# A change to a kernel

A Trainium2 kernel in raw Bass for eight cores. Each change is traced through the code before it is run; then its result is given, and at the end why.

## The reference

~~~python
import jax, jax.numpy as jnp
from jax import lax
import numpy as np
D_MODEL = 2048
BATCH = 4
SEQ = 2048
DEPTH = 1
CHUNK = 64
PLE_DIM = 256
EPS = 1e-6
MIX_A = D_MODEL // 2
CONV_GROUPS = 8
CONV_WIDTH = 3
MIX_B = D_MODEL // 2
GLA_HEADS = 4
GLA_DK_TOTAL = MIX_B // 2
GLA_DK = GLA_DK_TOTAL // GLA_HEADS
GLA_DV = MIX_B // GLA_HEADS
GLA_GATE_RANK = 16
GLA_TAU = 16.0
D_FF = ((8 * D_MODEL // 3 + 255) // 256) * 256
IN_SPLITS = (MIX_A, MIX_A, MIX_A,
             GLA_DK_TOTAL, GLA_DK_TOTAL, MIX_B, MIX_B, GLA_GATE_RANK,
             D_MODEL, D_MODEL)
IN_COLS = sum(IN_SPLITS)
kernel_name = "hybrid_shortconv_gla_gated_merge_block"
def rms_norm(x, gain):
    xf = x.astype(jnp.float32)
    y = xf * lax.rsqrt(jnp.mean(xf * xf, axis=-1, keepdims=True) + EPS)
    return (y * gain.astype(jnp.float32)).astype(x.dtype)
def short_conv_branch(u_x, u_b, u_c, conv_w, w_out):
    u = u_c * u_x
    y = lax.conv_general_dilated(
        u, conv_w[:, None, :].astype(u.dtype), window_strides=(1,),
        padding=[(CONV_WIDTH - 1, 0)],
        dimension_numbers=('NWC', 'WIO', 'NWC'),
        feature_group_count=MIX_A)
    return (u_b * y) @ w_out
def gla_branch(q, k, v, og, a_lr, w_alpha_up, b_alpha_up, head_gain, w_out):
    out_dtype = v.dtype
    bsz, seq = q.shape[0], q.shape[1]
    n = seq // CHUNK
    f32 = jnp.float32
    z = a_lr.astype(f32) @ w_alpha_up.astype(f32) + b_alpha_up.astype(f32)
    log_a = jax.nn.log_sigmoid(z) / GLA_TAU
    shp_k = (bsz, n, CHUNK, GLA_HEADS, GLA_DK)
    q = q.astype(f32).reshape(shp_k) * (GLA_DK ** -0.5)
    k = k.astype(f32).reshape(shp_k)
    v = v.astype(f32).reshape(bsz, n, CHUNK, GLA_HEADS, GLA_DV)
    b = jnp.cumsum(log_a.reshape(shp_k), axis=2)
    b_last = b[:, :, -1:]
    mid = b[:, :, CHUNK // 2:CHUNK // 2 + 1]
    a_fwd = jnp.einsum('bnthd,bnshd->bnhts', q * jnp.exp(b - mid), k * jnp.exp(mid - b))
    a_rev = jnp.einsum('bnthd,bnshd->bnhts', q * jnp.exp(mid - b), k * jnp.exp(b - mid))
    lower = jnp.tril(jnp.ones((CHUNK, CHUNK), dtype=bool))
    att = jnp.where(lower, a_fwd, a_rev)
    o_intra = jnp.einsum('bnhts,bnshv->bnthv', att, v)
    u_c = jnp.einsum('bnshd,bnshv->bnhdv', k * jnp.exp(b_last - b), v)
    decay = jnp.exp(b_last[:, :, 0])
    def step(state, inp):
        dec, upd = inp
        return dec[..., None] * state + upd, state
    s0 = jnp.zeros((bsz, GLA_HEADS, GLA_DK, GLA_DV), f32)
    _, s_in = lax.scan(step, s0, (jnp.moveaxis(decay, 1, 0), jnp.moveaxis(u_c, 1, 0)))
    s_in = jnp.moveaxis(s_in, 0, 1)
    o_inter = jnp.einsum('bnthd,bnhdv->bnthv', q * jnp.exp(b), s_in)
    o = (o_intra + o_inter).reshape(bsz, seq, GLA_HEADS, GLA_DV)
    o = o * lax.rsqrt(jnp.mean(o * o, axis=-1, keepdims=True) + EPS) * head_gain.astype(f32)
    o = o.reshape(bsz, seq, MIX_B) * jax.nn.silu(og.astype(f32))
    return o.astype(out_dtype) @ w_out
def setup_inputs(seed: int = 0) -> dict:
    key = jax.random.key(seed)
    ks = jax.random.split(key, 24)
    f32 = jnp.float32
    def nrm(k, shape, scale):
        return jax.random.normal(k, shape, f32) * scale
    def gain(k, dim):
        return 1.0 + 0.05 * jax.random.normal(k, (DEPTH, dim), f32)
    return {
        "x": nrm(ks[0], (BATCH, SEQ, D_MODEL), 1.0),
        "p": nrm(ks[1], (DEPTH, BATCH, SEQ, PLE_DIM), 1.0),
        "w_in": nrm(ks[2], (DEPTH, D_MODEL, IN_COLS), D_MODEL ** -0.5),
        "conv_w": nrm(ks[3], (DEPTH, CONV_WIDTH, MIX_A), CONV_WIDTH ** -0.5),
        "w_a_out": nrm(ks[4], (DEPTH, MIX_A, D_MODEL), MIX_A ** -0.5),
        "w_alpha_up": nrm(ks[5], (DEPTH, GLA_GATE_RANK, GLA_DK_TOTAL), GLA_GATE_RANK ** -0.5),
        "b_alpha_up": nrm(ks[6], (DEPTH, GLA_DK_TOTAL), 0.1),
        "gla_head_gain": gain(ks[7], GLA_DV),
        "w_b_out": nrm(ks[8], (DEPTH, MIX_B, D_MODEL), MIX_B ** -0.5),
        "w_mix_out": nrm(ks[9], (DEPTH, D_MODEL, D_MODEL), D_MODEL ** -0.5),
        "g_pre_mix": gain(ks[10], D_MODEL),
        "g_post_mix": gain(ks[11], D_MODEL),
        "g_pre_ffn": gain(ks[12], D_MODEL),
        "g_post_ffn": gain(ks[13], D_MODEL),
        "w_ff_gate": nrm(ks[14], (DEPTH, D_MODEL, D_FF), D_MODEL ** -0.5),
        "w_ff_up": nrm(ks[15], (DEPTH, D_MODEL, D_FF), D_MODEL ** -0.5),
        "w_ff_down": nrm(ks[16], (DEPTH, D_FF, D_MODEL), D_FF ** -0.5),
        "g_pre_ple": gain(ks[17], D_MODEL),
        "g_post_ple": gain(ks[18], D_MODEL),
        "w_ple_gate": nrm(ks[19], (DEPTH, D_MODEL, D_MODEL), D_MODEL ** -0.5),
        "w_ple_proj": nrm(ks[20], (DEPTH, PLE_DIM, D_MODEL), PLE_DIM ** -0.5),
    }
def reference(x, p, w_in, conv_w, w_a_out, w_alpha_up, b_alpha_up, gla_head_gain,
              w_b_out, w_mix_out, g_pre_mix, g_post_mix, g_pre_ffn, g_post_ffn,
              w_ff_gate, w_ff_up, w_ff_down, g_pre_ple, g_post_ple,
              w_ple_gate, w_ple_proj):
    split_idx = [int(c) for c in np.cumsum(IN_SPLITS)[:-1]]
    for i in range(DEPTH):
        h = rms_norm(x, g_pre_mix[i])
        proj = h @ w_in[i]
        (a_x, a_b, a_c, q, k, v, og, a_lr, gate_a, gate_b) = jnp.split(proj, split_idx, axis=-1)
        y_a = short_conv_branch(a_x, a_b, a_c, conv_w[i], w_a_out[i])
        y_b = gla_branch(q, k, v, og, a_lr, w_alpha_up[i], b_alpha_up[i],
                         gla_head_gain[i], w_b_out[i])
        mix = jax.nn.sigmoid(gate_a) * y_a + jax.nn.sigmoid(gate_b) * y_b
        x = x + rms_norm(mix @ w_mix_out[i], g_post_mix[i])
        h = rms_norm(x, g_pre_ffn[i])
        f = (jax.nn.silu(h @ w_ff_gate[i]) * (h @ w_ff_up[i])) @ w_ff_down[i]
        x = x + rms_norm(f, g_post_ffn[i])
        h = rms_norm(x, g_pre_ple[i])
        e = jax.nn.sigmoid(h @ w_ple_gate[i]) * (p[i] @ w_ple_proj[i])
        x = x + rms_norm(e, g_post_ple[i])
    return x
~~~

## The kernel

This version passes the check below. Parts that the changes do not touch are left out, as marked.

~~~python
import numpy as np
from contextlib import ExitStack
import ml_dtypes
import concourse.bass as bass
import concourse.mybir as mybir
from concourse.bass_utils import run_bass_kernel_spmd
F32 = mybir.dt.float32
BF16 = mybir.dt.bfloat16
AF = mybir.ActivationFunctionType
ALU = mybir.AluOpType
D = 2048
DFF = 5632
# ... lines 13 to 15 left out
QSCALE = 128 ** -0.5
TAU = 1.0 / 16.0
# ... lines 18 to 22 left out
class Buf:
    __slots__ = ("name", "w", "r", "base")
    def __init__(self, name, base=None):
        self.name = name
        self.w = {}
        self.r = {}
        self.base = dict(base) if base else {}
# ... lines 30 to 34 left out
class Eng:
    def __init__(self, name, sem):
        self.name = name
        self.sem = sem
        self.count = 0
        self.waited = {}
        self.prog = []
class Prog:
    def __init__(self, nc):
        self.nc = nc
        self.semcount = {}
        self.engs = {
            "pe": Eng("pe", "c_pe"),
            "act": Eng("act", "c_act"),
            "dve": Eng("dve", "c_dve"),
            "sp": Eng("sp", None),
            "pool": Eng("pool", None),
        }
        self.semnames = ["c_pe", "c_act", "c_dve"]
# ... lines 54 to 62 left out
    def _needs(self, E, reads, writes, partw):
# ... lines 64 to 74 left out
        for s, v in need.items():
            if E.name == "pe" and s == "c_pe":
                continue
            if E.waited.get(s, 0) < v:
                waits.append((s, v))
# ... lines 80 to 91 left out
    def emit(self, en, fn, reads=(), writes=(), partw=(), inc=True):
        E = self.engs[en]
        reads, writes, partw = self._flat(reads), self._flat(writes), self._flat(partw)
        if en != "pe":
            bank_r = [b for b in reads if b.name.startswith("bank")]
            if bank_r:
                reads = [b for b in reads if not b.name.startswith("bank")]
                writes = list(writes) + bank_r
        waits = self._needs(E, reads, writes, partw)
        if inc:
            E.count += 1
            ev = (E.sem, E.count)
            incs = [(E.sem, 1)]
        else:
            assert en == "pe"
            ev = (E.sem, E.count + 1)
            incs = []
        E.prog.append((waits, fn, incs))
        self._mark(ev, reads, writes, partw)
    def dma(self, en, sem, fn, reads=(), writes=(), partw=()):
        E = self.engs[en]
        if sem not in self.semcount:
            self.semcount[sem] = 0
            self.semnames.append(sem)
        reads, writes, partw = self._flat(reads), self._flat(writes), self._flat(partw)
# ... lines 117 to 119 left out
        E.prog.append((waits, fn, [(sem, 16)]))
        self._mark(ev, reads, writes, partw)
    def final_wait(self, en, sems):
        E = self.engs[en]
        waits = [(s, self.semcount[s]) for s in sems if self.semcount.get(s, 0) > 0]
        E.prog.append((waits, None, []))
# ... lines 126 to 147 left out
class Region:
    def __init__(self, lo, hi, ap, base):
        self.lo, self.hi, self.ap, self.base = lo, hi, ap, base
        self.bufs = []
# ... lines 152 to 155 left out
class Mem:
    def __init__(self, nc, nbytes):
        self.t = nc.alloc_sbuf_tensor("arena", [128, nbytes // 4], F32)
        self.free = [(0, nbytes)]
        self.past = []
# ... lines 161 to 172 left out
    def take(self, nbytes, dt=F32, pat=None, top=False, **kw):
        need = (nbytes + 63) // 64 * 64
        holes = sorted(self.free, reverse=top)
        for a, b in holes:
            if b - a >= need:
                lo = b - need if top else a
                self.free.remove((a, b))
                if lo > a:
                    self.free.append((a, lo))
                if lo + need < b:
                    self.free.append((lo + need, b))
                return Region(lo, lo + need, self.view(lo, nbytes, dt, pat, **kw), self.events(lo, lo + need))
        raise AssertionError(f"no room for {nbytes}: {sorted(self.free)}")
# ... lines 186 to 193 left out
    def drop(self, *regions):
        for r in regions:
            self.past.append((r.lo, r.hi, r.bufs))
            self.free.append((r.lo, r.hi))
        merged = []
        for a, b in sorted(self.free):
            if merged and merged[-1][1] == a:
                merged[-1] = (merged[-1][0], b)
            else:
                merged.append((a, b))
        self.free = merged
def build_program():
    nc = bass.Bass("TRN2", target_bir_lowering=False)
    P = Prog(nc)
# ... lines 208 to 216 left out
    w_v = din("w_v", [2, 128, 8192])
    w_og = din("w_og", [2, 128, 8192])
# ... lines 219 to 225 left out
    convw_d = din("convw", [128, 24])
    waug_d = din("waug", [33, 512])
    hg_d = din("hg", [1, 256])
    ident_d = din("ident", [128, 128], BF16)
    mfr_d = din("mfr", [128, 256], BF16)
    cm_d = din("cm", [128, 512])
    out_d = nc.dram_tensor("out", [NTOK, D], F32, kind="ExternalOutput").ap()
    x1_d = nc.dram_tensor("x1s", [NTOK, D], F32, kind="Internal").ap()
    M = Mem(nc, 212800)
    banks = [nc.alloc_psum_tensor(f"bank{i}", [128, 512], F32) for i in range(8)]
    bankbufs = [Buf(f"bank{i}") for i in range(8)]
    class Banks:
        def __init__(self, which):
            self.which = which
            self.n = 0
        def next(self):
            i = self.which[self.n % len(self.which)]
# ... lines 243 to 250 stand in the diff
    gcol = const(192, F32, "p (a b) -> p a b", a=3)
    convw = const(96, F32, "p (a b) -> p a b", a=8)
    ones = const(64, F32)
    stats = const(8 * 4 * 4, F32, "p (a b) -> p a b", a=8)
    ssqp = const(8 * 4 * 4, F32, "p (a b) -> p a b", a=8)
    hstat = const(8 * 4 * 4, F32, "p (a b) -> p a b", a=8)
    nbt = const(64, F32)
    rpost = const(64, F32)
    uh = const(64, F32)
    hTh = const(16 * 2 * 2, BF16, "p (k t) -> p k t", k=16)
    ring_lo = M.take(RING).lo
    B0 = ring_lo + RING
    gla_r = M.take(1024 + 2048 + 2048 + 512)
    hgb, waug, cmask = [M.view(gla_r.lo + a, b, F32) for a, b in ((0, 1024), (1024, 2048), (3072, 2048))]
    mfr = M.view(gla_r.lo + 5120, 512, BF16, "p (a b) -> p a b", a=2)
    cb = gla_r.buf("consts")
# ... lines 267 to 269 left out
    hstb = [Buf(f"hst{i}") for i in range(8)]
# ... lines 271 to 276 left out
    def wload(src):
        n = src.shape[-1]
        nbytes = (n * 2 + 63) // 64 * 64
        if ring["at"] + nbytes > RING:
            ring["at"] = 0
        lo, hi = ring["at"], ring["at"] + nbytes
        ring["at"] = hi
        base = {}
        kept = []
        for a, b, x in ring["live"]:
            if a < hi and lo < b:
                merge(base, x.all_events())
            else:
                kept.append((a, b, x))
        buf = Buf("w", base)
        ring["live"] = kept + [(lo, hi, buf)]
        flat = M.view(ring_lo + lo, n * 2, BF16)
        j = ring["n"] % len(wsems)
        ring["n"] += 1
        P.dma("pool", f"w{j}", lambda e: e.dma_start(out=flat, in_=src, max_dma_last_dim=8192), writes=[buf, wsems[j]])
        return flat, buf
    def wfixed(region, name, src):
        b = region.buf(name)
        P.dma("pool", f"wf_{name}", lambda e: e.dma_start(out=region.ap, in_=src, max_dma_last_dim=8192), writes=[b])
        return b
    def k3(flat, k):
        return flat.rearrange("p (k c) -> p k c", k=k)
    def act(out, in_, func, reads, writes=(), partw=(), **kw):
        P.emit("act", lambda e: e.activation(out=out, in_=in_, func=func, **kw), reads=reads, writes=writes, partw=partw)
    def tt(out, in0, in1, op, reads, writes=(), partw=()):
        P.emit("dve", lambda e: e.tensor_tensor(out=out, in0=in0, in1=in1, op=op), reads=reads, writes=writes, partw=partw)
    def stt(out, in0, scalar, in1, op0, op1, reads, writes=(), partw=()):
        P.emit("dve", lambda e: e.scalar_tensor_tensor(out=out, in0=in0, scalar=scalar, in1=in1, op0=op0, op1=op1), reads=reads, writes=writes, partw=partw)
    def mm(out_ap, bb, pairs, reads, first=True, start=True, stop=True):
        n = len(pairs)
        for j, (l, r) in enumerate(pairs):
            P.emit("pe", lambda e, l=l, r=r, j=j: e.matmul(out_ap, lhsT=l, rhs=r, start=(start and j == 0), stop=(stop and j == n - 1)),
                   reads=reads if j == 0 else (), writes=[bb] if (j == 0 and first) else (),
                   partw=[bb] if (j == 0 and not first) else (), inc=(j == n - 1))
    def transposes(bk, bb, ins, reads):
        ptv = bk[:, :].bitcast(BF16)
        n = len(ins)
        for j, a in enumerate(ins):
            P.emit("pe", lambda e, j=j, a=a: e.transpose(out=ptv[:, j * 128:(j + 1) * 128], in_=a, identity=ident),
                   reads=list(reads) + [cb] if j == 0 else (), writes=[bb] if j == 0 else (), inc=(j == n - 1))
        return ptv
    def rstd_ops(st, sb, n):
        act(st[:, 1:2], st[:, 0:1], AF.Ln, [sb], [sb], scale=1.0 / n, bias=EPS)
        act(st[:, 2:3], st[:, 1:2], AF.Exp, [sb], [sb], scale=-0.5)
    for dst, src in [(ident, ident_d), (gcol, gcol_d.rearrange("p (a b) -> p a b", a=3)),
                     (mfr, mfr_d.rearrange("p (a b) -> p a b", a=2)),
                     (convw, convw_d.rearrange("p (a b) -> p a b", a=8)),
                     (waug[0:33, :], waug_d), (cmask, cm_d)]:
        P.dma("sp", "ldc", lambda e, d=dst, s=src: e.dma_start(out=d, in_=s), partw=[cb])
# ... lines 331 to 333 left out
    class Stage:
        def __init__(self, name, n, nbytes, dt):
            self.regs = [M.take(nbytes, dt) for _ in range(n)]
            self.bufs = [r.buf(f"{name}{j}") for j, r in enumerate(self.regs)]
            self.name = name
            self.n = 0
        def next(self):
            j = self.n % len(self.regs)
            self.n += 1
            return j, self.regs[j].ap, self.bufs[j]
        def drop(self):
            M.drop(*self.regs)
    def load_tile(stage, src, row, reads=()):
# ... lines 347 to 357 left out
        for half in range(2):
# ... lines 359 to 363 left out
        for ptv, bb, half in tps:
# ... lines 365 to 399 left out
    for n, i in enumerate(order):
        nxt = order[n + 1] if n < 7 else None
# ... lines 402 to 412 left out
    def alr(half, hTx, hTxb):
        ts = slice(half * 512, (half + 1) * 512)
        bk, bb = dense.next()
        mm(bk[0:16, :], bb, [(wal[:, k, :], hTx[:, k, ts]) for k in range(16)], [walb, hTxb[half * 4:half * 4 + 4]])
        act(aug[0:16, ts], bk[0:16, :], AF.Copy, [bb], [augb[half]])
    def softplus(half, h, pool, sp, spb):
        bk, bb = pool.next()
        mm(bk[:, :], bb, [(waug[0:33, h * 128:(h + 1) * 128], aug[0:33, half * 512:(half + 1) * 512])], [augb[half], cb])
        act(sp, bk[:, :], AF.Exp, [bb], [spb], scale=-1.0)
        act(sp, sp, AF.Ln, [spb], [spb], bias=1.0)
    def scan(out, data0, data1, reads, writes):
        P.emit("dve", lambda e: e.tensor_tensor_scan(out=out, data0=data0, data1=data1, initial=0.0, op0=ALU.mult, op1=ALU.add),
               reads=reads, writes=writes)
# ... lines 426 to 429 left out
    def prefix_half(half, n0, between):
        alr(half, hTp, hTpb)
        def decay(h):
            sp, spb = ep_r[h % 2].ap, epb[h % 2]
            C, Cb = ep_r[2 + h % 4].ap, epb[2 + h % 4]
# ... lines 435 to 439 left out
            else:
                P.emit("dve", lambda e: e.tensor_scalar(out=nb_, in0=C[:, 511:512], scalar1=-TAU, scalar2=nb_, op0=ALU.mult, op1=ALU.add), reads=[Cb, nbb[h]], writes=[nbb[h]])
            act(C, C, AF.Exp, [Cb, nbb[h]], [Cb], scale=TAU, bias=nb_)
        def flip(h):
            bk, bb = little.next()
            kdT = kdT_r[h % 2].ap
            ptv = transposes(bk, bb, [kdT[:, i * 128:(i + 1) * 128] for i in range(4)], [kdTb[h % 2]])
            act(kdp[:, half * 4:half * 4 + 4, h * 128:(h + 1) * 128], ptv[:, 0:512].rearrange("p (i t) -> p i t", i=4), AF.Copy,
# ... lines 448 to 450 left out
        for h in range(4):
            bk, bb = dense.next()
            mm(bk[:, :], bb, [(wk[:, k, h * 128:(h + 1) * 128], hTp[:, k, half * 512:(half + 1) * 512]) for k in range(16)],
# ... lines 454 to 456 left out
            tt(kdT_r[h % 2].ap, bk[:, :], ep_r[2 + h % 4].ap, ALU.mult, [bb, epb[2 + h % 4]], [kdTb[h % 2]])
# ... lines 458 to 461 left out
    def between_b(h):
# ... lines 463 to 470 left out
        norm_ev(norm_tp(little, xnp[i].ap, xnpb[i]), 0, hTp[:, :, i * 128:(i + 1) * 128], hTpb[i])
    prefix_half(1, 4, between_b)
    P.emit("dve", lambda e: e.tensor_copy(out=hTh, in_=hTp[:, :, 1022:1024]), reads=[hTpb[7]], writes=[hThb])
# ... lines 474 to 477 left out
    def o_prep(i):
        _, xn, xnb = xn_own.next()
# ... lines 480 to 489 left out
    GT_r = M.take(16384, BF16, "p (c d) -> p c d", c=16)
    GT = GT_r.ap
    GTb = GT_r.buf("GT")
    o_prep(0)
    for c in range(16):
        bk, bb = dense.next()
        mm(bk[:, :], bb, [(xnp[i].ap[:, c * 128:(c + 1) * 128], kdp[:, i, :]) for i in order],
           [[xnpb[i] for i in order], [kdpb[i] for i in order]])
        act(GT[:, c, :], bk[:, :], AF.Copy, [bb], partw=[GTb], scale=gcol[:, 0, c:c + 1])
        if c % 2 == 1:
# ... lines 500 to 502 left out
            norm_ev(norm_tp(little, *own[i][1]), 0, hT[:, :, i * 128:(i + 1) * 128], hTb[i])
            if i + 3 < 8:
                o_load(i + 3)
    M.drop(*xnp, kdp_r, *ep_r, *kdT_r)
    xn_own.drop()
    xst.drop()
    wq_r = M.take(16384, BF16)
    wqb = wfixed(wq_r, "wq", w_q)
    wq = k3(wq_r.ap, 16)
    S_r = M.take(4096, F32, "p (h v) -> p h v", h=4)
    S = S_r.ap
    Sb = [S_r.buf(f"S{h}") for h in range(4)]
    ubT_r = M.take_at(B0 + 122880, 16384, BF16, "p (k t) -> p k t", k=8)
    ubT = ubT_r.ap
    ubTb = ubT_r.buf("ubT")
    kd_r = [M.take(2048, BF16, "p (i c) -> p i c", i=4) for _ in range(2)]
    kdb = [[r.buf(f"kd{j}{h}") for h in range(2)] for j, r in enumerate(kd_r)]
    v_r = [M.take(4096, BF16, "p (i c) -> p i c", i=4) for _ in range(2)]
# ... lines 521 to 527 stand in the diff
    kT_r = [M.take(1024, BF16) for _ in range(2)]
    kTb = [r.buf(f"kT{j}") for j, r in enumerate(kT_r)]
    sbf_r = [M.take(512, BF16) for _ in range(6)]
    sbfb = [r.buf(f"sbf{j}") for j, r in enumerate(sbf_r)]
    ubt_r = [M.take(1024, BF16) for _ in range(4)]
# ... lines 533 to 591 stand in the diff
            _, Ek, Er, Ef = [r.ap for r in E_r]
            tt(kT_r[hh].ap, bk[:, :], Ek, ALU.mult, [bb, Eb_[1]], [kTb[hh]])
            tt(kf, bk[:, :], Er, ALU.mult, [bb, Eb_[2]], [bb_[2]])
            tt(kr, bk[:, :], Ef, ALU.mult, [bb, Eb_[3]], [bb_[3]])
        def k_flip(self, hh):
            bk, bb = little.next()
            ptv = transposes(bk, bb, [kT_r[hh].ap[:, i * 128:(i + 1) * 128] for i in range(4)], [kTb[hh]])
            act(kd_r[self.j].ap[:, :, hh * 128:(hh + 1) * 128], ptv[:, 0:512].rearrange("p (i t) -> p i t", i=4), AF.Copy,
                [bb], [kdb[self.j][hh]])
        def v_block(self, i):
            bk, bb = dense.next()
            c0 = self.half * 512 + i * 128
            wv, wvb = self.wv
            mm(bk[:, :], bb, [(hT[:, k, c0:c0 + 128], wv[:, k, :]) for k in range(16)], [wvb, self.hb[i]])
            act(v_r[self.j].ap[:, i, :], bk[:, :], AF.Copy, [bb], [vb[self.j][i]])
        def og_block(self, i):
            bk, bb = dense.next()
            c0 = self.half * 512 + i * 128
            wo, wob = self.wo
            sg = SO_r[i].ap
            mm(bk[:, :], bb, [(hT[:, k, c0:c0 + 128], wo[:, k, :]) for k in range(16)], [wob, self.hb[i]])
# ... lines 613 to 661 stand in the diff
            bk, bb = little.next()
# ... lines 663 to 725 stand in the diff
    uab = ua_r.buf("ua")
    ux_r = [M.take(2048, F32) for _ in range(2)]
    uxb = [r.buf(f"ux{j}") for j, r in enumerate(ux_r)]
    u_r = [M.take(514 * 4, F32) for _ in range(2)]
    ub_ = [r.buf(f"u{j}") for j, r in enumerate(u_r)]
    y_r = [M.take(2048, F32) for _ in range(2)]
    yb = [r.buf(f"y{j}") for j, r in enumerate(y_r)]
    hal_r = M.take(64, F32)
    halb = hal_r.buf("hal")
    for cc in range(8):
        flat, wb = wload(w_conv[cc])
        wx, wbb, wc = [k3(flat[:, j * 2048:(j + 1) * 2048], 16) for j in range(3)]
        for half in range(2):
            ts = slice(half * 512, (half + 1) * 512)
            hb = hTb[half * 4:half * 4 + 4]
            q = half
            u, y, ux = u_r[q].ap, y_r[q].ap, ux_r[q].ap
            bkx, bbx = dense.next()
            mm(bkx[:, :], bbx, [(wx[:, k, :], hT[:, k, ts]) for k in range(16)], [wb, hb])
            act(ux, bkx[:, :], AF.Copy, [bbx], [uxb[q]])
            run_small()
            if half == 0:
                bkh, bbh = little.next()
                mm(bkh[:, 0:2], bbh, [(wx[:, k, :], hTh[:, k, :]) for k in range(16)], [wb, hThb])
                mm(bkh[:, 2:4], bbh, [(wc[:, k, :], hTh[:, k, :]) for k in range(16)], [wb, hThb], first=False)
                act(hal_r.ap[:, 0:2], bkh[:, 0:2], AF.Copy, [bbh], [halb])
                tt(u[:, 0:2], bkh[:, 2:4], hal_r.ap[:, 0:2], ALU.mult, [bbh, halb], [ub_[q]])
            else:
                P.emit("dve", lambda e, u=u, o=u_r[0].ap: e.tensor_copy(out=u[:, 0:2], in_=o[:, 512:514]), reads=[ub_[0]], writes=[ub_[q]])
            bkc, bbc = dense.next()
            mm(bkc[:, :], bbc, [(wc[:, k, :], hT[:, k, ts]) for k in range(16)], [wb, hb])
            tt(u[:, 2:514], bkc[:, :], ux, ALU.mult, [bbc, uxb[q]], partw=[ub_[q]])
            run_small()
            bkb, bbb = dense.next()
            mm(bkb[:, :], bbb, [(wbb[:, k, :], hT[:, k, ts]) for k in range(16)], [wb, hb])
            P.emit("dve", lambda e, u=u, y=y, cc=cc: e.tensor_scalar(out=y, in0=u[:, 0:512], scalar1=convw[:, cc, 0:1], scalar2=None, op0=ALU.mult),
                   reads=[ub_[q], cb], writes=[yb[q]])
            for j in (1, 2):
# ... lines 764 to 771 stand in the diff
    mixT = mix_r.ap
    mixb = [mix_r.buf("mix0"), mix_r.buf("mix1")]
    sga_r = [M.take(2048, F32) for _ in range(2)]
    sgab = [r.buf(f"sga{j}") for j, r in enumerate(sga_r)]
    sgc_r = [M.take(2048, F32) for _ in range(2)]
    sgcb = [r.buf(f"sgc{j}") for j, r in enumerate(sgc_r)]
    for dc in range(16):
        flat, wb = wload(w_gate[dc])
        wa = k3(flat[:, 0:1024], 8)
        wga = k3(flat[:, 1024:3072], 16)
        wbo = k3(flat[:, 3072:4096], 8)
        wgb = k3(flat[:, 4096:6144], 16)
        for half in range(2):
            ts = slice(half * 512, (half + 1) * 512)
            hb = hTb[half * 4:half * 4 + 4]
            sga, sgc = sga_r[half].ap, sgc_r[half].ap
            bga, bbga = every.next()
            mm(bga[:, :], bbga, [(wga[:, k, :], hT[:, k, ts]) for k in range(16)], [wb, hb])
            act(sga, bga[:, :], AF.Sigmoid, [bbga], [sgab[half]])
            bgb, bbgb = every.next()
            mm(bgb[:, :], bbgb, [(wgb[:, k, :], hT[:, k, ts]) for k in range(16)], [wb, hb])
            act(sgc, bgb[:, :], AF.Sigmoid, [bbgb], [sgcb[half]])
            bya, bbya = every.next()
            mm(bya[:, :], bbya, [(wa[:, k, :], ua[:, k, ts]) for k in range(8)], [wb, uab])
            tt(sga, bya[:, :], sga, ALU.mult, [bbya, sgab[half]], [sgab[half]])
            byb, bbyb = every.next()
            mm(byb[:, :], bbyb, [(wbo[:, k, :], ubT[:, k, ts]) for k in range(8)], [wb, ubTb])
            tt(sgc, byb[:, :], sgc, ALU.mult, [bbyb, sgcb[half]], [sgcb[half]])
            tt(mixT[:, dc, ts], sga, sgc, ALU.add, [sgab[half], sgcb[half]], partw=[mixb[half]])
    M.drop(hT_r, ua_r, ubT_r, *sga_r, *sgc_r)
    def at(lo, nbytes, dt=F32, pat=None, **kw):
# ... lines 803 to 813 left out
    gbs_b = [r.buf(f"gbs{j}") for j, r in enumerate(gbs_r)]
    def gain(j, cbk):
        ap, b = gbs_r[cbk].ap, gbs_b[cbk]
        P.dma("sp", f"ldg{cbk}", lambda e: e.dma_start(out=ap, in_=gpost_d[j, cbk * 512:(cbk + 1) * 512].partition_broadcast(128)), writes=[b])
    x1b = [Buf(f"x1d{i}") for i in range(8)]
    class Post:
        def __init__(self, parts, whole, spill, gi, hTn, hTnb, xn, xnb, pool, after_add):
            self.parts, self.whole, self.spill = parts, whole, spill
            self.gi, self.hTn, self.hTnb, self.xn, self.xnb = gi, hTn, hTnb, xn, xnb
            self.pool, self.after_add = pool, after_add
        def one(self, j):
            if j < 8:
                st = stats[:, j, :]
                P.emit("dve", lambda e: e.reduce_sum(out=st[:, 0:1], in_=ssqp[:, j, :], axis=mybir.AxisListType.X), reads=[ssqpb[j]], writes=[stb[j]])
                act(st[:, 1:2], st[:, 0:1], AF.Ln, [stb[j]], [stb[j]], scale=1.0 / D, bias=EPS)
                act(rpost[:, j:j + 1], st[:, 1:2], AF.Exp, [stb[j]], [rpostb[j]], scale=-0.5)
            if 1 <= j <= 8:
                i = j - 1
                t, tb = self.whole(i)
                xn, xnb = self.xn[i % 2], self.xnb[i % 2]
                norm_stat(i, t, tb, xn, xnb)
                act(xn[:, 0:1024], t[:, 0:1024], AF.Copy, [tb, stb[i]], [xnb], scale=stats[:, i, 2:3])
        def two(self, j):
            if 2 <= j <= 9:
                i = j - 2
                norm_ev(norm_tp(self.pool, self.xn[i % 2], self.xnb[i % 2]), self.gi, self.hTn[i], self.hTnb[i])
            if j < 8:
                for out, m, x, rds, wr in self.parts(j):
                    stt(out, m, rpost[:, j:j + 1], x, ALU.mult, ALU.add, [rpostb[j]] + rds, wr)
                if self.spill is not None:
                    done, doneb = self.whole(j)
                    P.dma("sp", f"spill{j}", lambda e: e.dma_start(out=self.spill[j * 128:(j + 1) * 128, :], in_=done), reads=[doneb], writes=[x1b[j]])
                self.after_add(j)
            if 1 <= j <= 8:
                u, ub = self.whole(j - 1)
                xn, xnb = self.xn[(j - 1) % 2], self.xnb[(j - 1) % 2]
                P.emit("dve", lambda e: e.tensor_scalar(out=xn[:, 1024:2048], in0=u[:, 1024:2048], scalar1=stats[:, j - 1, 2:3], scalar2=None, op0=ALU.mult),
                       reads=[ub, stb[j - 1]], partw=[xnb])
# ... lines 852 to 884 left out
    for cbk, tiles in ((0, range(8)), (1, range(8)), (2, range(4)), (3, range(4)), (2, range(4, 8)), (3, range(4, 8))):
        if cbk not in mixw:
            flat, wb = wload(w_mix[cbk])
            mixw[cbk] = (k3(flat, 16), wb)
        wv_, wb = mixw[cbk]
# ... lines 890 to 911 left out
    def ff_up(w, wb, fc, half, between=None):
        wg, wu = k3(w[:, 0:2048], 16), k3(w[:, 2048:4096], 16)
        ts = slice(half * 512, (half + 1) * 512)
# ... lines 915 to 922 left out
        bu, bbu = every.next()
# ... lines 924 to 927 left out
    first = []
# ... lines 929 to 949 left out
        bk, bb = every.next()
        ptv = transposes(bk, bb, [pbf[j].ap[:, 0:128], pbf[j].ap[:, 128:256]], [pbfb[j]])
        act(pT[:, :, i * 128:(i + 1) * 128], ptv[:, 0:256].rearrange("p (k t) -> p k t", k=2), AF.Copy, [bb], partw=[pTb])
    for fc in range(4, 44):
        w, wb = wload(w_ffu[fc])
        for half in range(2):
# ... lines 956 to 970 left out
    def down(cbk, part, i, bk, bb):
        wv_, wb = fdw[(cbk, part)]
        mm(bk[:, :], bb, [(hid[part * 11 + k][:, i * 128:(i + 1) * 128], wv_[:, k, :]) for k in range(11)],
           [wb, hidb[part * 11][i // 4], hidb[part * 11 + 10][i // 4]], first=(part == 0), start=(part == 0), stop=(part == 3))
    def fd_load(cbk, part):
        flat, wb = wload(w_fd[cbk][:, part * 5632:(part + 1) * 5632])
# ... lines 977 to 1049 left out
    def ple_part(s, c0, c1):
        flat, wb = wload(w_ple[s][:, c0 * 512:c1 * 512])
# ... lines 1052 to 1058 left out
    def ple_mm(i, s):
        ts = slice(i * 128, (i + 1) * 128)
# ... lines 1061 to 1063 left out
        for cols, wb in ple[s]:
# ... lines 1065 to 1080 left out
    def ple_front(i, s, table):
        bp, bbp, bg, bbg = ple_mm(i, s)
        sg, sb_ = sgs[len(done) % len(sgs)]
# ... lines 1084 to 1086 left out
    def ple_back(n):
        i, s, sg, sb_ = done[n]
        act(jk, sg, AF.Square, [sb_], [jkb], [ssqpb[i]], accum_out=ssqp[:, i, s:s + 1])
# ... lines 1090 to 1100 left out
    def finish(i, c0, c1):
        r = stats[:, i, 2:3]
        _, _, sg, sb_ = done[24 + i]
# ... lines 1104 to 1147 left out
    for c0, c1 in ((0, 768), (768, 1536), (1536, 2048)):
        finish(7, c0, c1)
        store(7, c0, c1)
    P.final_wait("sp", [f"stx{i}" for i in range(8)])
# ... lines 1152 to 1163 left out
def make_in_maps(inputs):
# ... lines 1165 to 1179 left out
    blk = lambda m, c0, nc_: m[:, c0:c0 + nc_].reshape(-1, 128, nc_).transpose(1, 0, 2).reshape(128, -1)
    cat = lambda *parts: np.concatenate(parts, axis=1)
    pack = lambda blocks: np.ascontiguousarray(np.stack(blocks, axis=0))
    one = lambda a: np.ascontiguousarray(a)
# ... lines 1184 to 1200 left out
        b, half = c // 2, c % 2
# ... lines 1202 to 1213 left out
        b, half = c // 2, c % 2
        out[b, half * NTOK:(half + 1) * NTOK] = np.asarray(res.results[c]["out"], dtype=np.float32)
    return out
~~~

## The check

Each version is built for the chip and then run in the instruction-level simulator with its race detector on. The run must end, and the outputs must be finite and agree with the reference within bounds. A version can fail by a data race, a semaphore race, a deadlock, NaN or inf, wrong values, a read of memory that it has not written, or a refusal by the build. The simulator fills memory that was never written with NaN and refuses most reads of bytes that still belong to an earlier tile. The race detector takes semaphore waits and drains, with what follows from them, as order. Queue order serves between TensorE's matmuls and transposes, except in the row-tile case below; on another engine it does not order a compute instruction's write after an earlier compute instruction's read, whatever the distance. It also counts as data races, when nothing orders them, two engines on one PSUM bank and 32-partition quadrant, reads included; two matmuls from different row tiles of one tiling mode into one bank and quadrant; and two Pool instructions in which different Q7 cores both read or both write the same 16 partitions, the cores being counted from each operand's start partition. A wait on an engine's compute instruction covers its earlier compute instructions. Most reads of SBUF or PSUM bytes last written under another tensor's name are refused, padding included.

## Change 1, to the kernel above

~~~diff
--- before.py
+++ after.py
@@ -243,8 +243,8 @@
             self.n += 1
             return banks[i], bankbufs[i]
     every = Banks(list(range(8)))
-    dense = Banks([0, 1, 2, 3])
-    little = Banks([4, 5, 6, 7])
+    dense = Banks([0, 1, 2])
+    little = Banks([3, 4, 5, 6, 7])
     def const(nbytes, dt=F32, pat=None, **kw):
         return M.take(nbytes, dt, pat, **kw).ap
     ident = const(256, BF16)
@@ -521,7 +521,7 @@
     vb = [[r.buf(f"v{j}{i}") for i in range(4)] for j, r in enumerate(v_r)]
     SO_r = [M.take(2048, F32) for _ in range(4)]
     SOb = [r.buf(f"so{j}") for j, r in enumerate(SO_r)]
-    QK_r = [[M.take(1024, BF16) for _ in range(6)] for _ in range(3)]
+    QK_r = [[M.take(1024, BF16) for _ in range(5)] for _ in range(4)]
     QKb = [[r.buf(f"qk{j}{n}") for n, r in enumerate(rs)] for j, rs in enumerate(QK_r)]
     E_r = [M.take(2048, F32) for _ in range(4)]
     Eb_ = [r.buf(f"E{j}") for j, r in enumerate(E_r)]
@@ -533,59 +533,68 @@
     ubtb = [r.buf(f"ubt{j}") for j, r in enumerate(ubt_r)]
     atm_r = [M.take(512, BF16, "p (a b) -> p a b", a=2) for _ in range(2)]
     atmb = [r.buf(f"atm{j}") for j, r in enumerate(atm_r)]
-    atT_r = [M.take(256, BF16) for _ in range(2)]
+    atT_r = [M.take(256, BF16) for _ in range(3)]
     atTb = [r.buf(f"atT{j}") for j, r in enumerate(atT_r)]
     on_r = M.take(1024, F32)
     onb = on_r.buf("on")
     jk_r = M.take(512, BF16)
     jkb = jk_r.buf("jk")
-    for j in range(3):
-        for n in (4, 5):
-            P.emit("dve", lambda e, a=QK_r[j][n].ap: e.memset(a, 0.0), writes=[QKb[j][n]])
     alr(0, hT, hTb)
     alr(1, hT, hTb)
     def chunks(a):
         return a.rearrange("p (c t) -> p c t", c=8)
-    def eprep(half, h):
-        (C, K_, R_, F_), (Cb, Kb, Rb, Fb) = [r.ap for r in E_r], Eb_
-        softplus(half, h, little, K_, Kb)
-        scan(C, cmask, K_, [cb, Kb], [Cb])
-        Cv = chunks(C)
-        tt(chunks(R_), Cv, Cv[:, :, 32:33].to_broadcast([128, 8, 64]), ALU.subtract, [Cb], [Rb])
-        tt(chunks(K_), Cv, Cv[:, :, 63:64].to_broadcast([128, 8, 64]), ALU.subtract, [Cb], [Kb])
-        act(F_, R_, AF.Exp, [Rb], [Fb], scale=-TAU)
-        act(R_, R_, AF.Exp, [Rb], [Rb], scale=TAU)
-        act(K_, K_, AF.Exp, [Kb], [Kb], scale=TAU)
-        act(C, C, AF.Exp, [Cb], [Cb], scale=-TAU)
+    class Decay:
+        def __init__(self, n, hh):
+            pair, self.half = n // 2, n % 2
+            self.h = pair * 2 + hh
+            j = dec_n["n"] % 4
+            dec_n["n"] += 1
+            self.out, self.outb = dec_r[j].ap[:, 0:8], dec_bufs[j]
+            dec_of[(pair, self.half, hh)], decs[(pair, self.half, hh)] = self.out, self.outb
+        def one(self):
+            softplus(self.half, self.h, little, E_r[1].ap, Eb_[1])
+        def two(self):
+            (C, K_, R_, _), (Cb, Kb, Rb, _) = [r.ap for r in E_r], Eb_
+            scan(C, cmask, K_, [cb, Kb], [Cb])
+            Cv = chunks(C)
+            tt(chunks(R_), Cv, Cv[:, :, 32:33].to_broadcast([128, 8, 64]), ALU.subtract, [Cb], [Rb])
+            tt(chunks(K_), Cv, Cv[:, :, 63:64].to_broadcast([128, 8, 64]), ALU.subtract, [Cb], [Kb])
+        def three(self):
+            (C, K_, R_, F_), (Cb, Kb, Rb, Fb) = [r.ap for r in E_r], Eb_
+            act(F_, R_, AF.Exp, [Rb], [Fb], scale=-TAU)
+            act(R_, R_, AF.Exp, [Rb], [Rb], scale=TAU)
+            act(K_, K_, AF.Exp, [Kb], [Kb], scale=TAU)
+            act(C, C, AF.Exp, [Cb], [Cb], scale=-TAU)
+        def four(self):
+            P.emit("dve", lambda e: e.tensor_copy(out=self.out, in_=chunks(E_r[0].ap)[:, :, 63]), reads=[Eb_[0]], writes=[self.outb])
     qk_n = {"n": 0}
     sbf_n = {"n": 0}
     class Step:
         def __init__(self, n):
-            self.pair, self.half = n // 2, n % 2
+            self.n, self.pair, self.half = n, n // 2, n % 2
             self.j = n % 2
             self.sets = {}
             self.sb = {}
+            self.ob = {}
             self.ts = slice(self.half * 512, (self.half + 1) * 512)
             self.hb = hTb[self.half * 4:self.half * 4 + 4]
         def q_block(self, hh):
             h = self.pair * 2 + hh
-            s_ = qk_n["n"] % 3
+            s_ = qk_n["n"] % 4
             qk_n["n"] += 1
             self.sets[hh] = s_
-            qf, qr, _, _, qA, qB = [r.ap for r in QK_r[s_]]
+            qf, qr, _, _, qe = [r.ap for r in QK_r[s_]]
             bb_ = QKb[s_]
             bk, bb = dense.next()
             mm(bk[:, :], bb, [(wq[:, k, h * 128:(h + 1) * 128], hT[:, k, self.ts]) for k in range(16)], [wqb, self.hb])
             Eb, _, Er, Ef = [r.ap for r in E_r]
             stt(qf, bk[:, :], QSCALE, Ef, ALU.mult, ALU.mult, [bb, Eb_[3]], [bb_[0]])
             stt(qr, bk[:, :], QSCALE, Er, ALU.mult, ALU.mult, [bb, Eb_[2]], [bb_[1]])
-            for par, o, n in ((0, qA, 4), (1, qB, 5)):
-                sel = lambda a, par=par: a.rearrange("p (i a t) -> p i a t", i=4, a=2)[:, :, par, :]
-                stt(sel(o), sel(bk[:, :]), QSCALE, sel(Eb), ALU.mult, ALU.mult, [bb, Eb_[0]], [bb_[n]])
+            stt(qe, bk[:, :], QSCALE, Eb, ALU.mult, ALU.mult, [bb, Eb_[0]], [bb_[4]])
         def k_block(self, hh):
             h = self.pair * 2 + hh
             s_ = self.sets[hh]
-            _, _, kf, kr, _, _ = [r.ap for r in QK_r[s_]]
+            _, _, kf, kr, _ = [r.ap for r in QK_r[s_]]
             bb_ = QKb[s_]
             bk, bb = dense.next()
             mm(bk[:, :], bb, [(wk[:, k, h * 128:(h + 1) * 128], hT[:, k, self.ts]) for k in range(16)], [wkb, self.hb])
@@ -613,49 +622,54 @@
             act(sg, bk[:, :], AF.Exp, [bb], [SOb[i]], scale=-1.0)
             act(sg, sg, AF.Ln, [SOb[i]], [SOb[i]], bias=1.0)
             act(sg, sg, AF.Exp, [SOb[i]], [SOb[i]], scale=-1.0)
-            tt(sg, bk[:, :], sg, ALU.mult, [bb, SOb[i]], [SOb[i]])
+            after(slot["n"] + 1, lambda: tt(sg, bk[:, :], sg, ALU.mult, [bb, SOb[i]], [SOb[i]]))
         def near(self, hh, i):
             h = self.pair * 2 + hh
             s_ = self.sets[hh]
-            qf, qr, kf, kr, _, _ = [r.ap for r in QK_r[s_]]
+            qf, qr, kf, kr, _ = [r.ap for r in QK_r[s_]]
             qkb = QKb[s_]
             ts = slice(i * 128, (i + 1) * 128)
-            a_ = i % 2
+            a_, t_ = i % 2, self.unit(hh, i) % 3
             bk, bb = little.next()
             mm(bk[:, 0:128], bb, [(kf[:, ts], qf[:, ts])], [qkb[2], qkb[0]])
             mm(bk[:, 128:256], bb, [(kr[:, ts], qr[:, ts])], [qkb[3], qkb[1]], first=False)
-            us = []
-            for hf in range(2):
-                bu, bbu = little.next()
+            us = [(bk, bb, 256), little.next() + (0,)]
+            for hf, (bu, bbu, o) in enumerate(us):
                 rows = slice(hf * 64, (hf + 1) * 64)
-                mm(bu[:, 0:256], bbu, [(kd_r[self.j].ap[rows, i, hh * 128:(hh + 1) * 128], v_r[self.j].ap[rows, i, hh * 256:(hh + 1) * 256])],
-                   [kdb[self.j][hh], vb[self.j][i]])
-                us.append((bu, bbu))
+                mm(bu[:, o:o + 256], bbu, [(kd_r[self.j].ap[rows, i, hh * 128:(hh + 1) * 128], v_r[self.j].ap[rows, i, hh * 256:(hh + 1) * 256])],
+                   [kdb[self.j][hh], vb[self.j][i]], first=(hf == 1))
             tt(atm_r[a_].ap, bk[:, 0:256].rearrange("p (a b) -> p a b", a=2), mfr, ALU.mult, [bb, cb], [atmb[a_]])
-            tt(atT_r[a_].ap, atm_r[a_].ap[:, 0, :], atm_r[a_].ap[:, 1, :], ALU.add, [atmb[a_]], [atTb[a_]])
             for hf in range(2):
                 c = 2 * i + hf
                 n = sbf_n["n"] % 6
                 sbf_n["n"] += 1
-                act(sbf_r[n].ap, S[:, h, :], AF.Copy, [Sb[h]], [sbfb[n]])
+                P.emit("dve", lambda e, n=n: e.tensor_copy(out=sbf_r[n].ap, in_=S[:, h, :]), reads=[Sb[h]], writes=[sbfb[n]])
                 self.sb[(hh, i, hf)] = n
-                bu, bbu = us[hf]
-                stt(S[:, h, :], S[:, h, :], dec_of[(self.pair, self.half, hh)][:, c:c + 1], bu[:, 0:256], ALU.mult, ALU.add,
+                bu, bbu, o = us[hf]
+                stt(S[:, h, :], S[:, h, :], dec_of[(self.pair, self.half, hh)][:, c:c + 1], bu[:, o:o + 256], ALU.mult, ALU.add,
                     [bbu, Sb[h], decs[(self.pair, self.half, hh)]], [Sb[h]])
+                if hf == 0:
+                    tt(atT_r[t_].ap, atm_r[a_].ap[:, 0, :], atm_r[a_].ap[:, 1, :], ALU.add, [atmb[a_]], [atTb[t_]])
+        def unit(self, hh, i):
+            return self.n * 8 + hh * 4 + i
         def far(self, hh, i):
-            h = self.pair * 2 + hh
             s_ = self.sets[hh]
-            qA, qB = QK_r[s_][4].ap, QK_r[s_][5].ap
-            qkb = QKb[s_]
-            ts = slice(i * 128, (i + 1) * 128)
+            qe = QK_r[s_][4].ap
+            t_ = self.unit(hh, i) % 3
             n0, n1 = self.sb[(hh, i, 0)], self.sb[(hh, i, 1)]
             bk, bb = little.next()
-            mm(bk[:, 0:256], bb, [(atT_r[i % 2].ap, v_r[self.j].ap[:, i, hh * 256:(hh + 1) * 256]),
-                                  (qA[:, ts], sbf_r[n0].ap), (qB[:, ts], sbf_r[n1].ap)],
-               [atTb[i % 2], vb[self.j][i], qkb[4], qkb[5], sbfb[n0], sbfb[n1]])
+            self.ob[(hh, i)] = (bk, bb)
+            mm(bk[:, 0:256], bb, [(atT_r[t_].ap, v_r[self.j].ap[:, i, hh * 256:(hh + 1) * 256])],
+               [atTb[t_], vb[self.j][i], QKb[s_][4], sbfb[n0], sbfb[n1]], stop=False)
+            for hf, n in ((0, n0), (1, n1)):
+                t0 = i * 128 + hf * 64
+                mm(bk[hf * 64:(hf + 1) * 64, 0:256], bb, [(qe[:, t0:t0 + 64], sbf_r[n].ap)], [sbfb[n]], first=False, start=False)
             hs, hb_ = hstat[:, hh * 4 + i, :], hstb[hh * 4 + i]
             act(jk_r.ap, bk[:, 0:256], AF.Square, [bb], [jkb, hb_], accum_out=hs[:, 0:1])
             rstd_ops(hs, hb_, 256)
+        def gated(self, hh, i):
+            bk, bb = self.ob[(hh, i)]
+            hs, hb_ = hstat[:, hh * 4 + i, :], hstb[hh * 4 + i]
             stt(on_r.ap, bk[:, 0:256], hs[:, 2:3], hgb, ALU.mult, ALU.mult, [bb, hb_, cb], [onb])
             tt(ubt_r[i].ap[:, hh * 256:(hh + 1) * 256], on_r.ap, SO_r[i].ap[:, hh * 256:(hh + 1) * 256], ALU.mult, [onb, SOb[i]], [ubtb[i]] if hh == 0 else (), [ubtb[i]] if hh else ())
         def out_flip(self, i):
@@ -663,63 +677,74 @@
             ptv = transposes(bk, bb, [ubt_r[i].ap[:, j * 128:(j + 1) * 128] for j in range(4)], [ubtb[i]])
             c0 = self.half * 512 + i * 128
             act(ubT[:, self.pair * 4:self.pair * 4 + 4, c0:c0 + 128], ptv[:, 0:512].rearrange("p (k t) -> p k t", k=4), AF.Copy, [bb], partw=[ubTb])
-        def small(self):
-            out = []
-            units = [(hh, i) for hh in range(2) for i in range(4)]
-            for n, (hh, i) in enumerate(units):
-                def go(n=n, hh=hh, i=i):
-                    self.near(hh, i)
-                    if n > 0:
-                        self.far(*units[n - 1])
-                    if n >= 6:
-                        self.out_flip(n - 6)
-                out.append(go)
-            out.append(lambda: (self.far(1, 3), self.out_flip(2)))
-            out.append(lambda: self.out_flip(3))
-            return out
     dec_of, decs = {}, {}
     dec_r = [M.take(64, F32) for _ in range(4)]
     dec_bufs = [r.buf(f"decr{j}") for j, r in enumerate(dec_r)]
     dec_n = {"n": 0}
-    def eprep_for(n, hh):
-        pair, half = n // 2, n % 2
-        j = dec_n["n"] % 4
-        dec_n["n"] += 1
-        dec_of[(pair, half, hh)] = dec_r[j].ap[:, 0:8]
-        decs[(pair, half, hh)] = dec_bufs[j]
-        eprep(half, pair * 2 + hh)
-        P.emit("dve", lambda e, o=dec_r[j].ap[:, 0:8]: e.tensor_copy(out=o, in_=chunks(E_r[0].ap)[:, :, 63]), reads=[Eb_[0]], writes=[dec_bufs[j]])
+    then = {}
+    slot = {"n": 0}
+    def after(n, f):
+        then.setdefault(n, []).append(f)
+    def run_small():
+        for f in then.pop(slot["n"], ()):
+            f()
+        slot["n"] += 1
     steps = [Step(n) for n in range(4)]
-    pending = []
-    def run_small():
-        if pending:
-            pending.pop(0)()
-    wvs = {}
-    eprep_for(0, 0)
+    decays = [Decay(n // 2, n % 2) for n in range(8)]
+    wv_of, wo_of = {}, {}
+    def load_v(pair):
+        flat, wb = wload(w_v[pair])
+        wv_of[pair] = (k3(flat, 16), wb)
+    def load_o(pair):
+        flat, wb = wload(w_og[pair])
+        wo_of[pair] = (k3(flat, 16), wb)
+    def seed(pair):
+        wv, wvb = wv_of[pair]
+        for h in (pair * 2, pair * 2 + 1):
+            bk, bb = dense.next()
+            c0 = (h % 2) * 256
+            mm(bk[:, 0:256], bb, [(GT[:, c, h * 128:(h + 1) * 128], wv[:, c, c0:c0 + 256]) for c in range(16)], [GTb, wvb])
+            act(S[:, h, :], bk[:, 0:256], AF.Copy, [bb], [Sb[h]])
+    load_v(0)
+    load_o(0)
+    for f in (decays[0].one, decays[0].two, decays[0].three, decays[0].four):
+        f()
     for n, stp in enumerate(steps):
-        if stp.half == 0:
-            flat, wb = wload(w_v[stp.pair])
-            wvs[stp.pair] = [(k3(flat, 16), wb)]
-            wv, wvb = wvs[stp.pair][0]
-            flat, wb = wload(w_og[stp.pair])
-            wvs[stp.pair].append((k3(flat, 16), wb))
-        stp.wv, stp.wo = wvs[stp.pair]
-        seq = [lambda: stp.q_block(0), lambda: stp.k_block(0), lambda: (eprep_for(n, 1), stp.v_block(0)), lambda: (stp.k_flip(0), stp.v_block(1)),
-               lambda: stp.v_block(2), lambda: stp.q_block(1), lambda: stp.k_block(1)]
-        seq += [lambda: (eprep_for(n + 1, 0) if n < 3 else None, stp.v_block(3)), lambda: (stp.k_flip(1), stp.og_block(0))]
-        seq += [lambda i=i: stp.og_block(i) for i in range(1, 4)]
-        for b, blk in enumerate(seq):
+        stp.wv, stp.wo = wv_of[stp.pair], wo_of.get(stp.pair)
+        og = [lambda i=i, p=steps[n - 1]: p.og_block(i) for i in range(4)] if n > 0 else []
+        blocks = [lambda: stp.q_block(0), lambda: stp.k_block(0)] + og[0:3] + [lambda: stp.v_block(0)] * (n == 0)
+        blocks += [lambda: stp.v_block(1)] * (n == 0) + [lambda: stp.q_block(1), lambda: stp.k_block(1)] + og[3:4]
+        blocks += [lambda i=i: stp.v_block(i) for i in range(2 if n == 0 else 0, 4)]
+        g0 = slot["n"]
+        q1 = g0 + (4 if n == 0 else 5)
+        nxt = g0 + len(blocks)
+        d1 = decays[2 * n + 1]
+        for g, f in ((g0 + 1, d1.one), (g0 + 2, d1.two), (g0 + 3, d1.three), (q1 - 1, d1.four), (g0 + 3, lambda p=stp: p.k_flip(0)), (q1 + 3, lambda p=stp: p.k_flip(1))):
+            after(g, f)
+        if n < 3:
+            d0 = decays[2 * n + 2]
+            for g, f in ((q1 + 1, d0.one), (q1 + 2, d0.two), (q1 + 3, d0.three), (nxt - 1, d0.four)):
+                after(g, f)
+        for u, (hh, i) in enumerate([(hh, i) for hh in range(2) for i in range(4)]):
+            g = nxt + 2 + u
+            after(g + 3, lambda p=stp, a=hh, i=i: p.gated(a, i))
+            if hh == 1:
+                after(g + 4, lambda p=stp, i=i: p.out_flip(i))
+            after(g + 2, lambda p=stp, a=hh, i=i: p.far(a, i))
+            after(g, lambda p=stp, a=hh, i=i: p.near(a, i))
+        for blk in blocks:
             blk()
             run_small()
         if stp.half == 0:
-            for h in (stp.pair * 2, stp.pair * 2 + 1):
-                bk, bb = dense.next()
-                c0 = (h % 2) * 256
-                mm(bk[:, 0:256], bb, [(GT[:, c, h * 128:(h + 1) * 128], wv[:, c, c0:c0 + 256]) for c in range(16)], [GTb, wvb])
-                act(S[:, h, :], bk[:, 0:256], AF.Copy, [bb], [Sb[h]])
-        while pending:
-            run_small()
-        pending = stp.small()
+            seed(stp.pair)
+        if n == 1:
+            load_v(1)
+        if n == 2:
+            load_o(1)
+            steps[2].wo = steps[3].wo = wo_of[1]
+    for i in range(4):
+        steps[3].og_block(i)
+        run_small()
     M.drop(wk_r, wal_r, wq_r, GT_r, aug_r)
     ua_r = M.take_at(B0 + 5632, 16384, BF16, "p (k t) -> p k t", k=8)
     ua = ua_r.ap
@@ -764,8 +789,7 @@
                 stt(y, u[:, j:j + 512], convw[:, cc, j:j + 1], y, ALU.mult, ALU.add, [ub_[q], cb, yb[q]], [yb[q]])
             tt(ua[:, cc, ts], bkb[:, :], y, ALU.mult, [bbb, yb[q]], partw=[uab])
             run_small()
-    while pending:
-        run_small()
+    assert not then, then
     M.drop(gla_r, S_r, *kd_r, *v_r, *SO_r, *[r for rs in QK_r for r in rs], *E_r, *kT_r, *sbf_r, *ubt_r, *atm_r, *atT_r, on_r, jk_r, *dec_r)
     M.drop(*ux_r, *u_r, *y_r, hal_r)
     mix_r = M.take_at(B0 + 90112, 32768, BF16, "p (k t) -> p k t", k=16)
~~~

### Trace

1. Hunks in order.
   - `dense` goes from 4 PSUM banks to 3 (0-2), `little` from 4 to 5 (3-7).
   - `QK_r` goes from 3 sets of 6 to 4 sets of 5 regions of 1024 bytes.
   - `atT_r` goes from 2 to 3. The memsets of regions 4 and 5 go. `eprep` becomes `Decay` with phases one to four. `q_block` writes one full `qe` instead of `qA` and `qB`.
   - `og_block` defers its last multiply by `after(slot["n"] + 1, ...)`. `near` puts one update in columns 256:512 of the score bank. `far` writes two 64-partition halves. `gated` is split off.
   - `small`, `pending` and `eprep_for` go. A slot table `then` replaces them, with weight loads, `seed` and a new block order; `og_block` of step n-1 now runs inside step n.
   - The conv tail's drain loop becomes `assert not then`.

2. Slot numbering. `run_small` pops `then[slot]`, runs that list in order of registration, then adds 1. Step 0 has blocks q0, k0, v0, v1, q1, k1, v2, v3 in slots 0-7, with `q1 = 4` and `nxt = 8`. Step 1 has `g0 = 8`: q0 8, k0 9, og0 10, og1 11, og2 12, q1 13, k1 14, og3 15, v0-v3 16-19, with `nxt = 20`. Step 2 takes 20-31 and step 3 takes 32-43. The trailing og blocks take 44-47, and conv starts at 48 with 48 calls. The last entry is step 3's flip at 46+7+4 = 57, so the assert holds.

3. Does each decay phase precede its use? Step 0's d1 has one at 1, two at 2, three and four at 3 in that list order, and q1 is block 4. The next d0 has one at 5 (after k1 read E), two at 6, three and four at 7, and step 1's q0 is 8. `dec_n` is set before `decays` is built. Slot reuse: `decays[4].four` overwrites `dec_r[0]` at 19, and step 0's last near is at 17. `decays[6].four` runs at 31, after step 1's last near at 29. This closes.

4. Is `qe` covered, given that only the first matmul of `far` lists `QKb[s_][4]`? The two half matmuls read `qe` one and two counts later. The next writer is `stt(qe, bk[:, :], ...)` in `q_block` two steps on. It also reads a dense bank whose matmul is later in the PE queue, and a wait on that covers the earlier PE instructions. Emission order: step 0's last far is at 19 and step 2's q0 at 20; step 1's last far is at 31 and step 3's q0 at 32. `qe` is fully written by its stt, so the removed memsets leave nothing unwritten.

5. PSUM in `far`. The first matmul starts the group over 128 partitions and columns 0:256. The halves at partitions 0:64 and 64:128 use `start=False`. The Trainium skill's PSUM page says a matmul without `first_mm` adds where the bit is set, and the first matmul set the bits in all four quadrants. K is 128 in all three, so there is no second row tile. The 64-column outputs start at partitions 0 and 64, which match column tiles.

6. PSUM in `near`. The hf=0 update uses rows 0:64 and goes into the score bank, after full-K matmuls. Those belong to another tiling mode, so this is not two row tiles of one mode. Its start clears bits but not data, and the two score products are already complete. The hf=1 update, rows 64:128, gets its own bank. Readers of the shared bank are DVE only, and `bb` carries the last PE event through `partw`. No conflict appears.

7. Do banks survive until their deferred readers? For `far`, the bank is read again by `gated` one slot later. In between come two near allocations, at most one flip, and either a conv halo, a `softplus` or a `k_flip`. That makes at most 4 of the 5-bank ring, so it holds. For og, the deferred multiply at slot s+1 follows one more dense block, and the ring is 3.

8. Other rings. `atT` with 3: far(u) is at g+2, and near(u+2) in that slot is registered later and uses another index. `sbf` holds 6, three units. `v_r` parity: step 2's v0 is at 28 and step 0's last far at 19. `kd_r`: step 2's first flip is at 23 and step 0's last near at 17. These close.

9. Weights. `load_v(1)` is issued after step 1, when v of pair 0 is done. `load_o(1)` comes after step 2, whose og blocks 22-24 and 27 belonged to step 1 and used `wo_of[0]`. `steps[2].wo` is set before step 3 runs step 2's og. `seed(1)` follows step 2, and pair 1's first near is at 34, after the seed. This closes.

10. Is `SO_r[i]` complete when `gated` reads it? In step 0, unit u has `g = nxt + 2 + u = 10 + u`, and gated runs at g+3 = 13+u.
    - i=0: og0 is block 10, multiply in slot 11, gated(0,0) at 13. Fine.
    - i=1: multiply at 12, gated at 14. Fine.
    - i=2: multiply at 13, gated at 15. Fine.
    - i=3: og3 is block 15, multiply in slot 16, and gated(0,3) is at 13+3 = 16. Both share a slot.

11. Which one runs first in slot 16? `after` appends: `then.setdefault(n, []).append(f)`. gated(0,3) is appended to `then[16]` in step 0's registration loop, before any block of step 0 runs. The multiply is appended only when og3 executes as block 15. So `run_small` at 16 emits `tt(ubt_r[3]..., on_r.ap, SO_r[3].ap[:, 0:256], ...)` first, then `tt(sg, bk[:, :], sg, ...)`.

12. What does `SO_r[3]` hold then? The three activations Exp, Ln and Exp have been emitted in block 15, so it holds exp(-ln(1+exp(-og))) = sigmoid(og). The dependency on `SOb[3]` makes gated wait for the last Exp, so it is ordered, written and finite. The factor og is missing: the branch gets o·sigmoid(og) where the reference has o·silu(og). gated(1,3), at 20, reads the completed product.

13. Does it recur? In step 1, nxt = 20, gated(0,3) is at 28, og3 is block 27 and its multiply is at 28, registered later. In step 2, nxt = 32, gated(0,3) is at 40, og3 is block 39 and its multiply is at 40. In step 3, og3 is block 47, its multiply is at 48 and gated(0,3) at 52, which is correct. So tile 3 of half 0 is wrong in heads 0 and 2, and tile 3 of half 1 in head 0. Each is 128 tokens by 256 columns on every core.

14. Overwrites of `SO_r`: step 1's og0 is block 22 and step 0's last gated is at 20. Step 3's og0 is block 44, where gated(1,0) of step 2 ran at 41. No further fault there.

15. Space. `QK_r` grows by 2048 bytes and `atT_r` by 256. The total and the earlier holes depend on left-out lines, so no sum is formed.

16. Weighing. Step 11 is fixed by Python list order and independent of any schedule. No race, hang or unwritten read was found beside it. The missing factor og has about unit scale and changes sign, so half of the gated GLA output for one 128-token tile, and a quarter for another, is unrelated to the reference. That flows through `w_b_out` into x and is not rounding noise. Expected: the kernel builds and runs to the end with finite but wrong outputs. The residual doubt is the unseen memory layout and the looseness of the bounds.

Verdict before the run: it gives wrong values (chance of passing: 6 in 100).

### Result

The version gave wrong values.

~~~text
output 0 (4, 2048, 2048): relative error 9.519e-02 (under 2e-2 is asked for); farthest at (1, 1511, 1019): 0.12644147872924805 for -2.499959707260132
~~~

## Trying a fix

Steps 11 to 13 found this fault. The message's farthest point, batch 1 row 1511, is local row 487 on core 3, inside tile 3 of half 0 (rows 384 to 511), where `gated(0, 3)` precedes the multiply. The 9.519e-02 fits the missing `og` factor.

~~~diff
--- before.py
+++ after.py
@@ -623,5 +623,5 @@
             act(sg, sg, AF.Ln, [SOb[i]], [SOb[i]], bias=1.0)
             act(sg, sg, AF.Exp, [SOb[i]], [SOb[i]], scale=-1.0)
-            after(slot["n"] + 1, lambda: tt(sg, bk[:, :], sg, ALU.mult, [bb, SOb[i]], [SOb[i]]))
+            then.setdefault(slot["n"] + 1, []).insert(0, lambda: tt(sg, bk[:, :], sg, ALU.mult, [bb, SOb[i]], [SOb[i]]))
         def near(self, hh, i):
             h = self.pair * 2 + hh
~~~

The multiply now heads its slot's list, so in slots 16, 28 and 40 `gated(0, 3)` reads sigmoid times `og`. Its slot is unchanged: one dense block still lies between the matmul and this read, within a ring of three. At most one such multiply falls in a slot, and nothing else there writes `SO_r`. No space or bank count changes. The small remaining risk is a second numerical fault hidden by the first. Chance of passing: 93 in 100.

The patched version passed the check.

The run confirms that emitting the multiply before `gated` in a shared slot restores agreement; the patched version was not run on a chip. This cures the fault and keeps the deferral. It also puts each og multiply before that slot's other entries on the vector engine, where only tile 3 needed it, so some freedom of order is given up. Emitting the multiply inside `og_block` would also do, without the deferral.

## Why change 1 failed

The deciding rule is the code's own: `run_small` emits a slot's list in the order of appending, and buffer tracking orders accesses only as they are emitted. A reader emitted before its writer waits for the previous write and is no race. Before the change `og_block` emitted its multiply itself, and every og block of a step ran before `pending = stp.small()` built the readers. A chip would execute the same instruction order and be harmed too.

The trace in hindsight. The forecast was right. Steps 10 and 11 decided it, and steps 12 and 13 hold on a recount: the missing factor, the ties at 28 and 40, and the extent over heads and halves. Step 4's waits rest on the left-out parts of `_needs`, and step 15 left space open; the first run's completed output settles that the build found room. The patched version keeps the same rings, `qe` and split output of `far`, so its pass shows that those doubts closed for the checker; on a chip they are not run.

To carry over. When a change defers a producer's last instruction through a slot table, compute the slot of each deferred write and of its consumer for every tile. The write's slot must not be the later one; where the two are equal, the write must stand before its consumer in the slot's list.
